# A change to a kernel

A Trainium2 kernel in Tile. Each change is traced through the code before it is run; then its result is given, and at the end why.

## The inputs

From the reference program:

~~~python
D_MODEL = 2048
BATCH = 1
SEQ = 256
DEPTH = 1
PLE_DIM = 256
M_HEADS = 4
M_QK_DIM = 128
M_V_DIM = 256
M_CONV = 4
M_CHUNK = 64
F_BIAS_LO = 3.0
F_BIAS_HI = 6.0
A_HEADS = 8
A_HEAD_DIM = 128
MOBA_BLOCK = 256
MOBA_TOPK = 3
A_QCHUNK = 16
ROPE_THETA = 500000.0
ROPE_DIM = A_HEAD_DIM // 4
D_FF = 4 * D_MODEL
EPS = 1e-6
M_QK_W = M_HEADS * M_QK_DIM
M_V_W = M_HEADS * M_V_DIM
A_W = A_HEADS * A_HEAD_DIM
SPLITS = (M_QK_W, M_QK_W, M_V_W, M_V_W, M_HEADS, M_HEADS, A_W, A_W, A_W, D_MODEL, D_MODEL)
IN_WIDTH = M_QK_W * 2 + M_V_W * 2 + M_HEADS * 2 + A_W * 3 + D_MODEL * 2
kernel_name = 'hybrid_mlstm_moba_block'
_first_inputs = setup_inputs
~~~

The reference program's inputs, by name, type and shape:

~~~text
x: float32 [1, 256, 2048]
p: float32 [1, 1, 256, 256]
positions: int32 [1, 256]
attn_norm: float32 [1, 2048]
w_in: float32 [1, 2048, 10248]
b_if: float32 [1, 2, 4]
conv_w: float32 [1, 4, 1024]
conv_b: float32 [1, 1024]
m_out_norm: float32 [1, 1024]
w_up_m: float32 [1, 1024, 2048]
w_up_a: float32 [1, 1024, 2048]
w_out: float32 [1, 2048, 2048]
mlp_norm: float32 [1, 2048]
w_ff1: float32 [1, 2048, 8192]
w_ff2: float32 [1, 8192, 2048]
ple_norm: float32 [1, 2048]
w_ple_gate: float32 [1, 2048, 2048]
w_ple_proj: float32 [1, 256, 2048]
final_norm: float32 [2048]
~~~

## The kernel

This version passes the check below.

~~~python
from contextlib import ExitStack
import numpy as np
import concourse.bass as bass
import concourse.tile as tile
from concourse import mybir
F32 = mybir.dt.float32
F32R = mybir.dt.float32r
I32 = mybir.dt.int32
AF = mybir.ActivationFunctionType
OP = mybir.AluOpType
AX = mybir.AxisListType
D = 2048
T = 256
FF = 8192
EPS = 1e-6
NEG = -3.0e38
MH, MQK, MV = 4, 128, 256
AH, DH = 8, 128
SCALE = 128 ** -0.5
OFF = dict(mq=0, mk=512, mv=1024, mo=2048, mi=3072, mf=3076, aq=3080, ak=4104, av=5128,
           gm=6152, ga=8200)
LOOK = 3
STAGE = 4
BEYOND = 0.4
HOP = 0.14
WARM = 10
ZBUFS = 6
C_G1, C_G2, C_G3, C_G4, C_CW, C_CB, C_MN, C_BIF = 0, 16, 32, 48, 64, 96, 104, 112
NCOL = 113
K_ID, K_CA, K_CB, K_FR, K_SG, NCON = 0, 128, 384, 768, 769, 770
def plan():
    g = []
    for n in range(2):
        g.append(("av", n))
    g += [("mq", 0), ("mk", 0), ("gate", 0), ("mv", 0), ("mv", 1), ("mo", 0), ("mo", 1)]
    for n in range(2):
        g += [("aq", n), ("ak", n)]
    for n in range(4):
        g += [("gm", n), ("um", n)]
    for n in range(4):
        g += [("ga", n), ("ua", n)]
    for n in range(4):
        g.append(("wo", n))
    for j in range(4):
        g += [("f1", 4 * j + n) for n in range(4)] + [("f2", 4 * j + n) for n in range(4)]
    for n in range(4):
        g += [("pp", n), ("pg", n)]
    return g
def pack_weights(w_in, w_up_m, w_up_a, w_out, w_ff1, w_ff2, w_pg, w_pp):
    def rows(w):
        return w.reshape(-1, 2, 128, 512).transpose(0, 2, 1, 3).reshape(-1, 128, 1024)
    def tiles(w):
        t = w.reshape(w.shape[0] // 128, 128, -1, 128).transpose(2, 0, 1, 3)
        return t.reshape(-1, 8, 128, 128).transpose(0, 2, 1, 3).reshape(-1, 128, 1024)
    out = []
    for name, n in plan():
        c = slice(512 * n, 512 * n + 512)
        if name == "gate":
            w = np.zeros((D, 128), np.float32)
            w[:, 0:4] = w_in[:, OFF["mi"]:OFF["mi"] + 4]
            w[:, 32:36] = w_in[:, OFF["mf"]:OFF["mf"] + 4]
        elif name in OFF:
            o = OFF[name] + 512 * n
            w = w_in[:, o:o + 512]
        elif name == "um":
            w = w_up_m[:, c]
        elif name == "ua":
            w = w_up_a[:, c]
        elif name == "wo":
            w = w_out[:, c]
        elif name == "f1":
            w = w_ff1[:, c]
        elif name == "f2":
            j, m = divmod(n, 4)
            w = w_ff2[2048 * j:2048 * j + 2048, 512 * m:512 * m + 512]
        elif name == "pg":
            w = w_pg[:, c]
        else:
            w = w_pp[:, c]
        out.append(rows(w) if name in ("av", "mv") else tiles(w))
    return np.concatenate(out)
class Block:
    def __init__(self, ctx, tc, aps):
        self.tc, self.nc, self.d = tc, tc.nc, aps
        E = ctx.enter_context
        self.cp = E(tc.tile_pool(name="const", bufs=1))
        self.sp = E(tc.tile_pool(name="stage", bufs=STAGE))
        self.wp = E(tc.tile_pool(name="w", bufs=LOOK + 1))
        self.bp = E(tc.tile_pool(name="blk", bufs=36))
        self.gp = E(tc.tile_pool(name="g4", bufs=11))
        self.tp = E(tc.tile_pool(name="tmp", bufs=2))
        self.ps = E(tc.tile_pool(name="ps", bufs=8, space=bass.MemoryType.PSUM))
        self.t = {"act": 0.0, "dve": 0.0, "pe": 0.0}
        self.when = {}
        self.last = 0.0
        self.forcing = False
        self.now = 0
        self.tasks = []
        self.done = set()
        self.open = 0
        self.inside = {}
        self.forced = []
        self.rest = None
    @staticmethod
    def span(ap):
        lo = ap.offset % ap.ap[0][0]
        return lo, lo + sum(st * (n - 1) for st, n in ap.ap[1:]) + 1
    def ready(self, *aps):
        r = 0.0
        for ap in aps:
            if hasattr(ap, "ap"):
                lo, hi = self.span(ap)
                for a, b, t in self.when.get(ap.name, ()):
                    if a < hi and lo < b:
                        r = max(r, t)
        return r
    def take(self, eng, cost, out, *ins):
        end = max(self.t[eng], self.ready(*ins)) + cost
        self.t[eng] = end
        lo, hi = self.span(out)
        old = self.when.get(out.name, ())
        self.when[out.name] = [w for w in old if not (lo <= w[0] and w[1] <= hi)]
        self.when[out.name].append((lo, hi, end + HOP))
        self.last = max(self.last, end + HOP)
    @staticmethod
    def n(ap):
        r = 1
        for s in ap.shape[1:]:
            r *= s
        return r
    def act(self, out, in_, func, **kw):
        aps = [v for v in kw.values() if hasattr(v, "ap")]
        self.take("act", (self.n(out) + 112 * (1 + len(aps))) / 1200, out, in_, *aps)
        self.nc.scalar.activation(out, in_, func, **kw)
    def copy(self, out, in_):
        self.take("act", (self.n(out) + 112) / 1200, out, in_)
        self.nc.scalar.copy(out, in_)
    def tcopy(self, out, in_):
        self.take("dve", (self.n(out) + 66) / 960, out, in_)
        self.nc.vector.tensor_copy(out, in_)
    def tt(self, out, a, b, op):
        self.take("dve", (self.n(out) + 66) / 960, out, a, b)
        self.nc.vector.tensor_tensor(out, a, b, op=op)
    def ts(self, out, a, s1, s2, op0, op1=None):
        self.take("dve", (self.n(out) + 66) / 960, out, a, s1, s2)
        if op1 is None:
            self.nc.vector.tensor_scalar(out, a, s1, None, op0)
        else:
            self.nc.vector.tensor_scalar(out, a, s1, s2, op0, op1)
    def stt(self, out, a, s, b, op0, op1):
        self.take("dve", (self.n(out) + 120) / 960, out, a, s, b)
        self.nc.vector.scalar_tensor_tensor(out, a, s, b, op0, op1)
    def scan(self, out, a, b, op0, op1):
        self.take("dve", (self.n(out) + 66) / 960, out, a, b)
        self.nc.vector.tensor_tensor_scan(out, a, b, 0.0, op0, op1)
    def rowmax(self, out, in_):
        self.take("dve", (self.n(in_) + 66) / 960, out, in_)
        self.nc.vector.reduce_max(out, in_, axis=AX.X)
    def shuffle(self, out, in_, mask):
        self.take("dve", (self.n(out) + 66) / 960, out, in_)
        self.nc.vector.stream_shuffle(out, in_, mask)
    def recip(self, out, in_):
        self.take("dve", (8 * self.n(out) + 66) / 960, out, in_)
        self.nc.vector.reciprocal(out, in_)
    def mm(self, out, lhsT, rhs, start=True, stop=True):
        passes = 1 if rhs.dtype == F32R else 4
        self.take("pe", passes * max(0.026, self.n(rhs) / 2400 + 0.0025), out, lhsT, rhs)
        self.nc.tensor.matmul(out, lhsT=lhsT, rhs=rhs, start=start, stop=stop)
    def flip(self, out, in_, ident):
        self.take("pe", 0.218, out, in_)
        self.nc.tensor.transpose(out, in_, ident)
    def spawn(self, gen, front=False):
        t = [gen, 0, 0.0]
        if front:
            self.tasks.insert(0, t)
        else:
            self.tasks.append(t)
    def advance(self, t):
        self.last = 0.0
        try:
            w = next(t[0])
            t[1] = self.now + (w or 0)
            if self.last:
                t[2] = self.last
        except StopIteration:
            self.tasks.remove(t)
    def side(self):
        lim = self.t["pe"] + BEYOND
        while True:
            busy = max(self.t["act"], self.t["dve"] + (1.14 if self.rest else 0.0))
            can = [t for t in self.tasks if t[1] <= self.now and t[2] <= lim]
            if busy >= lim or not can:
                return
            base = min(self.t["act"], self.t["dve"])
            self.advance(min(can, key=lambda t: max(t[2], base)))
            lim = self.t["pe"] + BEYOND
    def force(self, what):
        self.forced.append((self.now, what))
        assert self.tasks, what
        self.forcing = True
        for t in list(self.tasks):
            if t in self.tasks:
                self.advance(t)
        self.forcing = False
    def wait(self, *keys):
        while not all(k in self.done for k in keys):
            yield 1
    def settle(self, *aps):
        while self.ready(*aps) > self.t["pe"] and not self.forcing:
            yield 1
    def bank(self):
        while self.open >= 3:
            yield 1
        self.open += 1
        return self.new_bank()
    def enter(self, kind, limit=2):
        while self.inside.get(kind, 0) >= limit:
            yield 1
        self.inside[kind] = self.inside.get(kind, 0) + 1
    def leave(self, kind):
        self.inside[kind] -= 1
    def free(self):
        self.open -= 1
    def split(self, blk, src, gain=None):
        if gain is None:
            self.copy(blk[:, 0:T], src)
            self.tt(blk[:, T:], src, blk[:, 0:T].bitcast(F32), OP.subtract)
        else:
            self.act(blk[:, 0:T], src, AF.Copy, scale=gain)
            self.stt(blk[:, T:], src, gain, blk[:, 0:T].bitcast(F32), OP.mult, OP.subtract)
    def splits(self, blks, srcs, gains=None):
        prev = None
        for i in range(len(blks) + 1):
            if i < len(blks):
                b, s, g = blks[i], srcs[i], gains[i] if gains else None
                if g is None:
                    self.copy(b[:, 0:T], s)
                else:
                    self.act(b[:, 0:T], s, AF.Copy, scale=g)
            if prev is not None:
                b, s, g = prev
                if g is None:
                    self.tt(b[:, T:], s, b[:, 0:T].bitcast(F32), OP.subtract)
                else:
                    self.stt(b[:, T:], s, g, b[:, 0:T].bitcast(F32), OP.mult, OP.subtract)
            prev = (b, s, g)
            yield
    def blk(self):
        return self.bp.tile([128, 512], F32R, name="blk")
    def dma(self, i):
        if i >= self.nchunk:
            return
        t = self.sp.tile([128, 1024], F32, name="wst")
        self.stage[i] = t
        self.nc.sync.dma_start(out=t, in_=self.d["w"][i])
    def prep(self, i):
        if i >= self.nchunk:
            return
        s = self.stage.pop(i)
        h = self.wp.tile([128, 1024], F32R, name="wh")
        l = self.wp.tile([128, 1024], F32R, name="wl")
        self.t["act"] = max(self.t["act"], self.t["pe"])
        self.copy(h, s)
        self.w[i] = (h, l)
        self.rest = (l, s, h)
    def prep_rest(self, i):
        if self.rest:
            l, s, h = self.rest
            self.tt(l, s, h.bitcast(F32), OP.subtract)
            self.rest = None
            self.dma(i + STAGE)
    def load_x(self, q, a, b):
        self.nc.sync.dma_start(out=self.x[q][:, a:b], in_=self.d["x"][:, 4 * q + a:4 * q + b])
    def warm_up(self):
        t = self.ps.tile([128, 512], F32, name="acc")
        for _ in range(WARM):
            self.mm(t[:, 0:128], self.ones, self.ones)
    def xt(self, k):
        return self.x[k // 4][:, k % 4]
    def square_in(self, key, src):
        sq = self.tp.tile([128, T], F32, name="sq", bufs=3)
        self.act(sq, src, AF.Square)
        yield
        if key not in self.acc:
            self.acc[key] = self.tp.tile([128, T], F32, name="nacc", bufs=1)
            self.tcopy(self.acc[key], sq)
        else:
            self.tt(self.acc[key], self.acc[key], sq, OP.add)
        self.summed[key] = self.summed.get(key, 0) + 1
    def rsqrt(self, y, v):
        s = self.tp.tile(list(v.shape), F32, name="rs_s")
        self.act(s, v, AF.Sqrt)
        self.recip(y, s)
        self.stt(s, y, -0.5, y, OP.mult, OP.mult)
        self.tt(s, s, v, OP.mult)
        self.stt(y, s, 1.5, y, OP.add, OP.mult)
    def spread(self, col):
        rd = self.tp.tile([128, 2, 128], F32, name="rd", bufs=2)
        self.tt(rd, self.ident[:, None, :].broadcast_to([128, 2, 128]),
                col[:, :, None].broadcast_to([128, 2, 128]), OP.mult)
        return rd
    def stats(self, key):
        while self.summed.get(key, 0) < 16:
            yield 1
        acc = self.acc[key]
        yield from self.settle(acc)
        ps = yield from self.bank()
        for b in range(2):
            self.mm(ps[:, b:b + 1], acc[:, 128 * b:128 * b + 128], self.ones[:, 0:1])
        yield
        v = self.tp.tile([128, 2], F32, name="st_v")
        self.ts(v, ps[:, 0:2], 1.0 / D, EPS, OP.mult, OP.add)
        y = self.cp.tile([128, 2], F32, name=f"r{key}")
        self.rsqrt(y, v)
        self.rcol[key] = y
        rd = self.spread(y)
        yield
        yield from self.settle(rd)
        self.mm(ps[:, 256:512], self.ones, rd.rearrange("p b t -> p (b t)"))
        if key == 4:
            self.rb[key] = ps[:, 256:512]
            return
        yield
        rb = self.tp.tile([128, T], F32, name="rb")
        self.copy(rb, ps[:, 256:512])
        self.free()
        self.rb[key] = rb
        self.done.add(f"rb{key}")
    def by_token(self, g4, key):
        self.tt(g4, g4, self.rb[key][:, None, :].broadcast_to([128, 4, T]), OP.mult)
    def gather(self, dst, ps):
        lo = self.tp.tile([128, T], F32, name="lo", bufs=4)
        self.copy(lo, ps[:, T:512])
        self.tt(dst, ps[:, 0:T], lo, OP.add)
    def new4(self):
        return self.gp.tile([128, 4, T], F32, name="g4")
    def evac_v(self, name, n, ps):
        for b in range(2):
            t = self.bp.tile([128, 512], F32, name="blk")
            self.copy(t, ps[b])
            self.val[name, n, b] = t
        self.spawn(self.scale_v(name, n), front=True)
    def evac(self, name, n, m, ps):
        if name == "gate":
            g = self.tp.tile([128, T], F32, name="gates", bufs=1)[0:36]
            lo = self.tp.tile([128, T], F32, name="lo", bufs=4)
            self.copy(lo[0:36], ps[0:36, T:512])
            self.tt(g, ps[0:36, 0:T], lo[0:36], OP.add)
            self.spawn(self.gates(g), front=True)
        elif name in ("wo", "f2"):
            k = 4 * (n % 4) + m
            x = self.xt(k)
            self.tt(x, x, ps[:, 0:T], OP.add)
            self.tt(x, x, ps[:, T:512], OP.add)
            if name == "wo":
                self.spawn(self.next_operand(2, C_G2, k), front=True)
            elif n >= 12:
                self.spawn(self.next_operand(3, C_G3, k), front=True)
        elif name in ("f1", "pg"):
            while self.inside.get("z", 0) >= ZBUFS:
                self.force((name, n, m))
            self.inside["z"] = self.inside.get("z", 0) + 1
            z = self.tp.tile([128, T], F32, name="z", bufs=ZBUFS)
            self.gather(z, ps)
            self.spawn((self.hidden if name == "f1" else self.ple)(4 * n + m, z), front=True)
        else:
            if m == 0:
                self.val[name, n] = self.new4()
            g4 = self.val[name, n]
            if name == "pp":
                self.copy(g4[:, m], ps[:, 0:T])
            else:
                self.gather(g4[:, m], ps)
            if name == "ua":
                self.spawn(self.merge_a(n, m), front=True)
            elif m == 3 and name != "pp":
                self.spawn({"mq": self.conv, "mk": self.conv, "aq": self.rope, "ak": self.rope,
                            "mo": self.sigm, "gm": self.sigm, "ga": self.sigm,
                            "um": self.merge_m}[name](name, n))
    def col(self, c):
        return self.cols[:, c:c + 1]
    def first_stats(self):
        for k in range(16):
            yield from self.square_in(1, self.xt(k))
            yield
        yield from self.stats(1)
    def halves(self, blk, src, gain=None):
        if gain is None:
            self.copy(blk[:, 0:T], src)
            yield
            self.tt(blk[:, T:], src, blk[:, 0:T].bitcast(F32), OP.subtract)
        else:
            self.act(blk[:, 0:T], src, AF.Copy, scale=gain)
            yield
            self.stt(blk[:, T:], src, gain, blk[:, 0:T].bitcast(F32), OP.mult, OP.subtract)
    def next_operand(self, key, gain, k):
        blk = self.blk()
        yield from self.halves(blk, self.xt(k), self.col(gain + k))
        self.opd[f"u{key}"][k] = blk
        yield
        yield from self.square_in(key, self.xt(k))
        if k == 15:
            yield
            yield from self.stats(key)
    def hidden(self, k, z):
        yield from self.wait("rb2")
        self.tt(z, z, self.rb[2], OP.mult)
        self.stt(z, z, 0.0, z, OP.max, OP.mult)
        yield
        blk = self.blk()
        yield from self.halves(blk, z)
        self.inside["z"] -= 1
        self.opd["hid", k // 16][k % 16] = blk
    def tables(self):
        yield 5
        tab = self.new4()
        pos = tab[0:32, 0].bitcast(I32)
        self.nc.sync.dma_start(out=pos, in_=self.d["pos"].broadcast_to([32, T]))
        yield 2
        ang, n = tab[0:32, 1], tab[0:32, 2]
        self.tcopy(ang, pos)
        self.ts(ang, ang, self.con[0:32, K_FR:K_FR + 1], None, OP.mult)
        self.ts(n, ang, float(np.float32(1.0 / (2.0 * np.pi))), 12582912.0, OP.mult, OP.add)
        self.ts(n, n, -12582912.0, None, OP.add)
        yield
        c1, c2, c3 = 6.25, 0.03125, 0.0019350051879882812
        for c in (c1, c2, c3, 2.0 * np.pi - c1 - c2 - c3):
            self.stt(ang, n, -float(c), ang, OP.mult, OP.add)
        yield
        pi = float(np.nextafter(np.float32(np.pi), np.float32(0)))
        self.ts(ang, ang, pi, -pi, OP.min, OP.max)
        self.sin = self.cp.tile([32, T], F32, name="sin")
        self.cos = self.cp.tile([32, T], F32, name="cos")
        self.act(self.sin, ang, AF.Sin)
        self.act(n, ang, AF.Sin, scale=0.5)
        self.act(n, n, AF.Square)
        self.ts(self.cos, n, -2.0, 1.0, OP.mult, OP.add)
        self.ts(self.sin, self.sin, self.con[0:32, K_SG:K_SG + 1], None, OP.mult)
        self.done.add("rot")
    def scale_v(self, name, n):
        yield from self.wait("rb1")
        for b in range(2):
            t = self.val[name, n, b]
            self.act(t, t, AF.Copy, scale=self.rcol[1][:, b:b + 1])
            yield
        self.done.add(f"{name}{n}")
    def rope(self, name, n):
        yield from self.wait("rb1", "rot")
        g4 = self.val[name, n]
        self.by_token(g4, 1)
        yield
        r = g4[0:32]
        sh = self.new4()[0:32]
        mask = [(i + 16) % 32 for i in range(32)]
        self.shuffle(sh, r, mask)
        yield
        self.tt(sh, sh, self.sin[:, None, :].broadcast_to([32, 4, T]), OP.mult)
        yield
        self.tt(r, r, self.cos[:, None, :].broadcast_to([32, 4, T]), OP.mult)
        yield
        self.tt(r, r, sh, OP.add)
        self.done.add(f"{name}{n}")
        if name == "ak":
            for h in range(4 * n, 4 * n + 4):
                self.spawn(self.attend(h))
    def sigm(self, name, n):
        yield from self.wait("rb1")
        self.by_token(self.val[name, n], 1)
        yield
        yield from self.wait("mem")
        self.act(self.val[name, n], self.val[name, n], AF.Sigmoid)
        self.done.add(f"{name}{n}")
    def conv(self, name, n):
        yield from self.wait("rb1")
        g4 = self.val[name, n]
        self.by_token(g4, 1)
        yield
        a4 = self.new4()
        t0 = 0 if name == "mq" else 4
        w = lambda m, j: self.col(C_CW + 4 * (t0 + m) + j)
        for m in range(4):
            self.act(a4[:, m], g4[:, m], AF.Identity, scale=w(m, 3), bias=self.col(C_CB + t0 + m))
        yield
        for m in range(4):
            for s in (1, 2, 3):
                self.stt(a4[:, m, s:], g4[:, m, 0:T - s], w(m, 3 - s), a4[:, m, s:], OP.mult, OP.add)
            yield
        self.act(g4, a4, AF.Sigmoid)
        yield
        self.stt(a4.rearrange("p m t -> p (m t)"), a4.rearrange("p m t -> p (m t)"),
                 1.0 if name == "mq" else SCALE, g4.rearrange("p m t -> p (m t)"),
                 OP.mult, OP.mult)
        self.val[name, n] = a4
        self.done.add(name)
    def gates(self, g):
        yield from self.wait("rb1", "mq", "mk")
        rows = self.new4()
        self.tt(g, g, self.rb[1][0:36], OP.mult)
        yield
        self.nc.scalar.preload_act_table_set("natural_log_exp_and_others")
        ii, ff, ab, F = (rows[0:4, k] for k in range(4))
        self.act(ii, g[0:4], AF.Identity, bias=self.cols[0:4, C_BIF:C_BIF + 1])
        self.act(ff, g[32:36], AF.Identity, bias=self.cols[32:36, C_BIF:C_BIF + 1])
        yield
        self.act(ab, ff, AF.Abs)
        self.act(ab, ab, AF.Exp, scale=-1.0)
        self.act(ab, ab, AF.Ln, bias=1.0)
        yield
        self.stt(ab, ff, 0.0, ab, OP.min, OP.subtract)
        self.scan(F, self.ones4, ab, OP.mult, OP.add)
        u, M = ii, ff
        self.tt(u, ii, F, OP.subtract)
        yield
        self.scan(M, u, u, OP.max, OP.max)
        self.tt(F, F, M, OP.add)
        self.ts(M, M, -1.0, None, OP.mult)
        yield
        yield from self.settle(u, F)
        ps = yield from self.bank()
        for b in range(2):
            c = slice(128 * b, 128 * b + 128)
            self.flip(ps[:, 4 * b:4 * b + 4], u[:, c], self.ident[0:4, 0:4])
            self.flip(ps[:, 8 + 4 * b:12 + 4 * b], F[:, c], self.ident[0:4, 0:4])
        yield
        self.ucol = self.cp.tile([128, 8], F32, name="ucol")
        self.emcol = self.cp.tile([128, 8], F32, name="emcol")
        self.tcopy(self.ucol, ps[:, 0:8])
        self.act(self.emcol, ps[:, 8:16], AF.Exp, scale=-1.0)
        self.free()
        self.nM = M
        self.den = self.cp.tile([128, 8], F32, name="den")
        self.msq = self.cp.tile([128, 8], F32, name="msq")
        self.num = {}
        for h in range(MH):
            self.spawn(self.memory(h))
        self.spawn(self.read_out())
    def memory(self, h):
        yield from self.wait("mv0" if h < 2 else "mv1")
        yield from self.enter("mem")
        q, k = self.val["mq", 0][:, h], self.val["mk", 0][:, h]
        yield from self.settle(self.nM, q, k)
        bc = yield from self.bank()
        self.mm(bc[:, 0:256], self.ident[0:4, h:h + 1].broadcast_to([4, 128]), self.nM)
        yield
        dm = self.tp.tile([128, 384], F32, name="dm")
        self.tt(dm[:, 0:256], bc[:, 0:256], self.maskA, OP.add)
        self.tt(dm[:, 256:384], bc[:, 128:256], self.maskA[:, 0:128], OP.add)
        self.free()
        yield
        self.act(dm[:, 0:256], dm[:, 0:256], AF.Exp, bias=self.ucol[:, h:h + 1])
        self.act(dm[:, 256:384], dm[:, 256:384], AF.Exp, bias=self.ucol[:, 4 + h:5 + h])
        st = yield from self.bank()
        self.mm(st[:, 0:256], k[:, 0:128], q)
        self.mm(st[:, 256:384], k[:, 128:256], q[:, 128:256])
        yield
        self.tt(dm, st[:, 0:384], dm, OP.mult)
        self.free()
        yield
        yield from self.settle(dm)
        nm = yield from self.bank()
        v = [self.val["mv", h // 2, b] for b in range(2)]
        for f in range(2):
            c = slice(256 * (h % 2) + 128 * f, 256 * (h % 2) + 128 * f + 128)
            self.mm(nm[:, 256 * f:256 * f + 256], v[0][:, c], dm[:, 0:256], stop=False)
            self.mm(nm[:, 256 * f + 128:256 * f + 256], v[1][:, c], dm[:, 256:384], start=False)
        d = yield from self.bank()
        one = self.ones[:, 0:1]
        self.mm(d[:, 0:1], dm[:, 0:128], one)
        self.mm(d[:, 1:2], dm[:, 128:256], one, stop=False)
        self.mm(d[:, 1:2], dm[:, 256:384], one, start=False)
        yield
        sq = self.tp.tile([128, 512], F32, name="nsq")
        self.act(sq, nm, AF.Square)
        nu = self.bp.tile([128, 512], F32, name="blk")
        self.tcopy(nu, nm)
        self.num[h] = nu
        self.free()
        yield
        self.tt(sq[:, 0:256], sq[:, 0:256], sq[:, 256:512], OP.add)
        yield
        yield from self.settle(sq)
        for b in range(2):
            self.mm(d[:, 2 + b:3 + b], sq[:, 128 * b:128 * b + 128], one)
        yield
        self.tcopy(self.den[:, 2 * h:2 * h + 2], d[:, 0:2])
        self.tcopy(self.msq[:, 2 * h:2 * h + 2], d[:, 2:4])
        self.free()
        self.done.add(f"mem{h}")
        self.leave("mem")
    def read_out(self):
        yield from self.wait(*[f"mem{h}" for h in range(MH)])
        w = lambda k: self.tp.tile([128, 8], F32, name=k, bufs=1)
        nd, t, rr = w("ro_n"), w("ro_t"), w("ro_r")
        self.act(nd, self.den, AF.Abs)
        self.tt(nd.rearrange("p (h b) -> p h b", b=2), nd.rearrange("p (h b) -> p h b", b=2),
                self.emcol.rearrange("p (b h) -> p h b", b=2), OP.max)
        self.ts(nd, nd, 3.0e38, None, OP.min)
        self.recip(nd, nd)
        self.stt(t, self.msq, 1.0 / MV, nd, OP.mult, OP.mult)
        self.tt(t, t, nd, OP.mult)
        self.ts(t, t, EPS, None, OP.add)
        self.rsqrt(rr, t)
        self.tt(rr, rr, nd, OP.mult)
        self.done.add("mem")
        yield
        yield from self.wait("mo0", "mo1")
        for h in range(MH):
            rd = self.spread(rr[:, 2 * h:2 * h + 2])
            yield
            yield from self.settle(rd)
            ps = yield from self.bank()
            self.mm(ps[:, 0:256], self.ones, rd.rearrange("p b t -> p (b t)"))
            yield
            for f in range(2):
                k = 2 * h + f
                a = self.tp.tile([128, T], F32, name="hmt", bufs=2)
                self.stt(a, self.num[h][:, 256 * f:256 * f + 256], self.col(C_MN + k),
                         ps[:, 0:256], OP.mult, OP.mult)
                self.tt(a, a, self.val["mo", k // 4][:, k % 4], OP.mult)
                self.opd["hm"][k] = self.blk()
                self.split(self.opd["hm"][k], a)
                if f:
                    self.free()
                yield
    def attend(self, h):
        n, m = divmod(h, 4)
        q, k = self.val["aq", n][:, m], self.val["ak", n][:, m]
        yield from self.enter("att")
        yield from self.settle(q, k)
        ps = yield from self.bank()
        self.mm(ps[:, 0:128], q[:, 0:128], k[:, 0:128])
        self.mm(ps[:, 128:384], q[:, 128:256], k)
        yield
        s = self.tp.tile([128, 384], F32, name="as")
        self.tt(s, ps[:, 0:384], self.maskB, OP.add)
        self.free()
        mx = self.tp.tile([128, 4], F32, name="amx")
        self.rowmax(mx[:, 0:1], s[:, 0:128])
        self.rowmax(mx[:, 1:2], s[:, 128:384])
        self.ts(mx[:, 0:2], mx[:, 0:2], -SCALE, None, OP.mult)
        yield
        for b, c in enumerate((slice(0, 128), slice(128, 384))):
            self.act(s[:, c], s[:, c], AF.Exp, scale=SCALE, bias=mx[:, b:b + 1],
                     accum_out=mx[:, 2 + b:3 + b])
        yield
        self.recip(mx[:, 2:4], mx[:, 2:4])
        self.ts(s[:, 0:128], s[:, 0:128], mx[:, 2:3], None, OP.mult)
        self.ts(s[:, 128:384], s[:, 128:384], mx[:, 3:4], None, OP.mult)
        yield
        yield from self.settle(s)
        tr = yield from self.bank()
        for b in range(3):
            c = slice(128 * b, 128 * b + 128)
            self.flip(tr[:, c], s[:, c], self.ident)
        yield
        pt = self.tp.tile([128, 384], F32, name="apt")
        self.copy(pt, tr[:, 0:384])
        self.free()
        yield
        yield from self.settle(pt)
        o = yield from self.bank()
        c = slice(128 * m, 128 * m + 128)
        self.mm(o[:, 0:256], self.val["av", n, 0][:, c], pt[:, 0:256], stop=False)
        self.mm(o[:, 128:256], self.val["av", n, 1][:, c], pt[:, 256:384], start=False)
        yield
        self.opd["ha"][h] = self.blk()
        self.split(self.opd["ha"][h], o[:, 0:T])
        self.free()
        self.leave("att")
    def merge_m(self, name, n):
        yield from self.wait(f"gm{n}")
        m4 = self.val["um", n]
        self.tt(m4, m4, self.val.pop(("gm", n)), OP.mult)
        self.done.add(f"um{n}")
    def merge_a(self, n, m):
        yield from self.wait(f"ga{n}", f"um{n}")
        a = self.val["ua", n][:, m]
        self.tt(a, a, self.val["ga", n][:, m], OP.mult)
        self.tt(a, a, self.val["um", n][:, m], OP.add)
        yield
        blk = self.blk()
        yield from self.halves(blk, a)
        self.opd["mg"][4 * n + m] = blk
    def ple(self, k, z):
        yield from self.wait("rb3")
        self.tt(z, z, self.rb[3], OP.mult)
        yield
        self.act(z, z, AF.Sigmoid)
        yield
        x = self.xt(k)
        self.tt(z, z, self.val["pp", k // 4][:, k % 4], OP.mult)
        self.tt(x, x, z, OP.add)
        self.inside["z"] -= 1
        yield
        yield from self.square_in(4, x)
        self.act(x, x, AF.Copy, scale=self.col(C_G4 + k))
    def load_p(self):
        pin = self.new4()
        self.nc.sync.dma_start(out=pin[:, 0:2], in_=self.d["p"])
        yield 4
        for k in range(2):
            self.opd["p"][k] = self.blk()
            self.split(self.opd["p"][k], pin[:, k])
            yield
    def operand(self, name, n):
        return {"um": "hm", "ua": "ha", "wo": "mg", "f1": "u2", "f2": ("hid", n // 4),
                "pg": "u3", "pp": "p"}.get(name, "u1")
    @staticmethod
    def depth(name):
        return {"um": 8, "ua": 8, "pp": 2}.get(name, 16)
    def units(self, name, c):
        if name in ("av", "mv"):
            return [(0, 2 * c), (0, 2 * c + 1)]
        return [divmod(8 * c + u, self.depth(name)) for u in range(8)]
    def new_bank(self):
        return self.ps.tile([128, 512], F32, name="acc")
    def run(self):
        nc, d = self.nc, self.d
        groups = plan()
        chunks = []
        for name, n in groups:
            c = {"gate": 2, "um": 4, "ua": 4, "pp": 1}.get(name, 8)
            chunks += [(name, n, i, c) for i in range(c)]
        self.nchunk = len(chunks)
        assert self.nchunk == d["w"].shape[0]
        self.stage, self.w, self.val, self.acc, self.rb, self.rcol = {}, {}, {}, {}, {}, {}
        self.summed = {}
        self.opd = {k: {} for k in ("u1", "u2", "u3", "hm", "ha", "mg", "p")}
        for j in range(4):
            self.opd["hid", j] = {}
        self.ones = self.cp.tile([128, 128], F32, name="ones")
        nc.vector.memset(self.ones, 1.0)
        self.warm_up()
        nc.scalar.preload_act_table_set("sqrt_and_others")
        self.x = {q: self.new4() for q in range(4)}
        t = self.sp.tile([128, 1024], F32, name="wst")
        self.stage[0] = t
        self.load_x(0, 0, 1)
        self.cols = self.cp.tile([128, NCOL], F32, name="cols")
        nc.scalar.dma_start(out=self.cols, in_=d["cols"])
        nc.sync.dma_start(out=t[:, 0:512], in_=d["w"][0][:, 0:512])
        self.load_x(0, 1, 2)
        nc.sync.dma_start(out=t[:, 512:1024], in_=d["w"][0][:, 512:1024])
        self.load_x(0, 2, 4)
        for q in range(1, 4):
            self.dma(q)
            self.load_x(q, 0, 4)
        self.con = self.cp.tile([128, NCON], F32, name="con")
        self.ident = self.con[:, K_ID:K_ID + 128]
        self.maskA = self.con[:, K_CA:K_CA + 256]
        self.maskB = self.con[:, K_CB:K_CB + 384]
        self.ones4 = self.cp.tile([4, T], F32, name="ones4")
        nc.vector.memset(self.ones4, 1.0)
        def load_u(k):
            self.opd["u1"][k] = self.blk()
            self.split(self.opd["u1"][k], self.xt(k), self.col(C_G1 + k))
        s, h, l = self.stage.pop(0), *(self.wp.tile([128, 1024], F32R, name=k) for k in ("wh", "wl"))
        self.w[0] = (h, l)
        for k in range(2):
            load_u(k)
            c = slice(512 * k, 512 * k + 512)
            self.copy(h[:, c], s[:, c])
            self.tt(l[:, c], s[:, c], h[:, c].bitcast(F32), OP.subtract)
        self.dma(STAGE)
        for i in range(1, LOOK):
            self.prep(i)
            load_u(2 * i)
            self.prep_rest(i)
            load_u(2 * i + 1)
        self.spawn(self.first_stats())
        self.spawn(self.tables())
        banks = {}
        for i, (name, n, c, nch) in enumerate(chunks):
            self.now = i
            if 2 * i + 7 < 16:
                load_u(2 * i + 6)
                load_u(2 * i + 7)
            if c == 0 and name == "ua":
                self.x[n] = self.new4()
                self.load_x(n, 0, 4)
            if i == 2:
                nc.sync.dma_start(out=self.con, in_=d["con"])
            if c == 0 and (name, n) == ("f2", 8):
                self.spawn(self.load_p())
            self.prep(i + LOOK)
            h, l = self.w.pop(i)
            src = self.opd[self.operand(name, n)]
            units, out = self.units(name, c), []
            for m, k in units:
                while k not in src:
                    self.force((name, n, c))
            if name in ("av", "mv"):
                if c == 0:
                    banks = [self.new_bank() for _ in range(2)]
                order = [(u, p, b) for u in range(2) for p in range(3) for b in range(2)]
                if c == nch - 1:
                    order = [(u, p, b) for b in range(2) for u in range(2) for p in range(3)]
                for u, p, b in order:
                    k = units[u][1]
                    wt = (h, h, l)[p][:, 512 * u:512 * u + 512]
                    o = T * (p == 1) + 128 * b
                    self.mm(banks[b], src[k][:, o:o + 128], wt, start=k == 0 and p == 0,
                            stop=k == 15 and p == 2)
                if c == nch - 1:
                    out.append((self.evac_v, name, n, banks))
            else:
                nk = self.depth(name)
                for u, (m, k) in enumerate(units):
                    if k == 0:
                        ps = self.new_bank()
                    wc = slice(128 * u, 128 * u + 128)
                    a = src[k]
                    if name == "pp":
                        self.mm(ps[:, 0:T], h[:, wc], a[:, 0:T], start=k == 0, stop=False)
                        self.mm(ps[:, 0:T], h[:, wc], a[:, T:], start=False, stop=False)
                    else:
                        self.mm(ps, h[:, wc], a, start=k == 0, stop=False)
                    self.mm(ps[:, 0:T], l[:, wc], a[:, 0:T], start=False, stop=k == nk - 1)
                    if k == nk - 1:
                        out.append((self.evac, name, n, m, ps))
            self.side()
            self.prep_rest(i + LOOK)
            for f, *args in out:
                f(*args)
        while self.tasks:
            self.force("end")
        self.finish()
    def finish(self):
        self.forcing = True
        for _ in self.stats(4):
            pass
        for k, n in ((0, 1), (1, 1), (2, 2), (4, 4), (8, 4), (12, 4)):
            t = self.x[k // 4][:, k % 4:k % 4 + n]
            self.tt(t, t, self.rb[4][:, None, :].broadcast_to([128, n, T]), OP.mult)
            self.nc.sync.dma_start(out=self.d["out"][:, k:k + n], in_=t)
def body(tc, aps):
    with ExitStack() as ctx:
        b = Block(ctx, tc, aps)
        ctx.enter_context(tc.manual_schedule())
        b.run()
        return b
def lay_out(x, p, positions, attn_norm, w_in, b_if, conv_w, conv_b, m_out_norm, w_up_m, w_up_a,
            w_out, mlp_norm, w_ff1, w_ff2, ple_norm, w_ple_gate, w_ple_proj, final_norm):
    f = np.float32
    tiles = lambda v: np.asarray(v).reshape(-1, 128).T
    feat = lambda a: np.ascontiguousarray(
        np.asarray(a).T.reshape(-1, 128, T).transpose(1, 0, 2))
    bif = np.zeros((128, 1), f)
    bif[0:4, 0] = np.asarray(b_if)[0, 0]
    bif[32:36, 0] = np.asarray(b_if)[0, 1]
    cw = np.asarray(conv_w)[0].reshape(4, 8, 128).transpose(2, 1, 0).reshape(128, 32)
    cols = np.concatenate([tiles(attn_norm), tiles(mlp_norm), tiles(ple_norm), tiles(final_norm),
                           cw, tiles(conv_b), tiles(m_out_norm), bif], axis=1)
    con = np.zeros((128, NCON), f)
    con[:, K_ID:K_ID + 128] = np.eye(128, dtype=f)
    i = np.arange(128)
    con[:, K_CA:K_CA + 128][i[None, :] < i[:, None]] = NEG
    con[:, K_CB:K_CB + 128][i[None, :] > i[:, None]] = NEG
    con[:, K_CB + 256:K_CB + 384][i[None, :] > i[:, None]] = NEG
    con[0:32, K_FR] = f(500000.0) ** (-(np.arange(32) % 16).astype(f) * f(2.0) / f(32.0))
    con[0:16, K_SG], con[16:32, K_SG] = -1.0, 1.0
    c = np.ascontiguousarray
    return {
        "x": feat(np.asarray(x)[0]), "p": feat(np.asarray(p)[0, 0]),
        "pos": c(np.asarray(positions).reshape(1, T)), "cols": c(cols), "con": con,
        "w": pack_weights(*[np.asarray(w)[0] for w in (w_in, w_up_m, w_up_a, w_out, w_ff1, w_ff2,
                                                       w_ple_gate, w_ple_proj)]),
    }
def kernel(**inputs):
    import concourse.bacc as _bacc
    import concourse.tile as _tile
    from concourse.bass_utils import run_bass_kernel_spmd as _run
    nc = _bacc.Bacc("TRN2", target_bir_lowering=False, num_devices=1)
    arrays = lay_out(**inputs)
    aps = {n: nc.dram_tensor(n, a.shape, mybir.dt.from_np(a.dtype), kind="ExternalInput").ap()
           for n, a in arrays.items()}
    aps["out"] = nc.dram_tensor("out_0_dram", (128, 16, T), F32, kind="ExternalOutput").ap()
    with _tile.TileContext(nc) as tc:
        body(tc, aps)
    r = _run(nc, [arrays], core_ids=[0])
    out = np.asarray(r.results[0]["out_0_dram"])
    return np.ascontiguousarray(out.transpose(1, 0, 2).reshape(D, T).T)[None]
~~~

## The check

Each version is built for the chip and then run in the instruction-level simulator with its race detector on. The run must end, and the outputs must be finite and agree with the reference within bounds. A version can fail by a data race, a semaphore race, a deadlock, NaN or inf, wrong values, a read of memory that it has not written, or a refusal by the build. The simulator fills memory that was never written with NaN and refuses most reads of bytes that still belong to an earlier tile. Tile gives a tile its slot at its first write; tiles of one tag take their slots in the order in which the code first writes them, while other ready work may be reordered; a deadlock over slots is found when the kernel is built.

## Change 1, to the kernel above

~~~diff
--- before.py
+++ after.py
@@ -20,7 +20,7 @@
 OFF = dict(mq=0, mk=512, mv=1024, mo=2048, mi=3072, mf=3076, aq=3080, ak=4104, av=5128,
            gm=6152, ga=8200)
 LOOK = 3
-STAGE = 4
+STAGE = 3
 BEYOND = 0.4
 HOP = 0.14
 WARM = 10
@@ -78,7 +78,8 @@
         else:
             w = w_pp[:, c]
         out.append(rows(w) if name in ("av", "mv") else tiles(w))
-    return np.concatenate(out)
+    a = np.concatenate(out)
+    return np.ascontiguousarray(a.reshape(-1, 2, 128, 1024).transpose(0, 2, 1, 3))
 class Block:
     def __init__(self, ctx, tc, aps):
         self.tc, self.nc, self.d = tc, tc.nc, aps
@@ -86,8 +87,8 @@
         self.cp = E(tc.tile_pool(name="const", bufs=1))
         self.sp = E(tc.tile_pool(name="stage", bufs=STAGE))
         self.wp = E(tc.tile_pool(name="w", bufs=LOOK + 1))
-        self.bp = E(tc.tile_pool(name="blk", bufs=36))
-        self.gp = E(tc.tile_pool(name="g4", bufs=11))
+        self.bp = E(tc.tile_pool(name="blk", bufs=34))
+        self.gp = E(tc.tile_pool(name="g4", bufs=10))
         self.tp = E(tc.tile_pool(name="tmp", bufs=2))
         self.ps = E(tc.tile_pool(name="ps", bufs=8, space=bass.MemoryType.PSUM))
         self.t = {"act": 0.0, "dve": 0.0, "pe": 0.0}
@@ -228,47 +229,38 @@
         else:
             self.act(blk[:, 0:T], src, AF.Copy, scale=gain)
             self.stt(blk[:, T:], src, gain, blk[:, 0:T].bitcast(F32), OP.mult, OP.subtract)
-    def splits(self, blks, srcs, gains=None):
-        prev = None
-        for i in range(len(blks) + 1):
-            if i < len(blks):
-                b, s, g = blks[i], srcs[i], gains[i] if gains else None
-                if g is None:
-                    self.copy(b[:, 0:T], s)
-                else:
-                    self.act(b[:, 0:T], s, AF.Copy, scale=g)
-            if prev is not None:
-                b, s, g = prev
-                if g is None:
-                    self.tt(b[:, T:], s, b[:, 0:T].bitcast(F32), OP.subtract)
-                else:
-                    self.stt(b[:, T:], s, g, b[:, 0:T].bitcast(F32), OP.mult, OP.subtract)
-            prev = (b, s, g)
-            yield
     def blk(self):
         return self.bp.tile([128, 512], F32R, name="blk")
-    def dma(self, i):
+    def dma(self, p):
+        if 2 * p >= self.nchunk:
+            return
+        t = self.sp.tile([128, 2, 1024], F32, name="wst")
+        self.stage[p] = t
+        if p:
+            self.nc.sync.dma_start(out=t, in_=self.d["w"][p])
+    def load_w(self, p, a, b):
+        t = self.stage[p].rearrange("p c n -> p (c n)")
+        src = self.d["w"][p].rearrange("p c n -> p (c n)")
+        self.nc.sync.dma_start(out=t[:, a:b], in_=src[:, a:b])
+    def prep(self, i, parts=1):
         if i >= self.nchunk:
             return
-        t = self.sp.tile([128, 1024], F32, name="wst")
-        self.stage[i] = t
-        self.nc.sync.dma_start(out=t, in_=self.d["w"][i])
-    def prep(self, i):
-        if i >= self.nchunk:
-            return
-        s = self.stage.pop(i)
+        s = self.stage[i // 2][:, i % 2]
         h = self.wp.tile([128, 1024], F32R, name="wh")
         l = self.wp.tile([128, 1024], F32R, name="wl")
-        self.t["act"] = max(self.t["act"], self.t["pe"])
-        self.copy(h, s)
         self.w[i] = (h, l)
         self.rest = (l, s, h)
+        self.t["act"] = max(self.t["act"], self.t["pe"])
+        if parts == 1:
+            self.copy(h, s)
     def prep_rest(self, i):
         if self.rest:
             l, s, h = self.rest
             self.tt(l, s, h.bitcast(F32), OP.subtract)
             self.rest = None
-            self.dma(i + STAGE)
+            if i % 2:
+                del self.stage[i // 2]
+                self.dma(i // 2 + STAGE)
     def load_x(self, q, a, b):
         self.nc.sync.dma_start(out=self.x[q][:, a:b], in_=self.d["x"][:, 4 * q + a:4 * q + b])
     def warm_up(self):
@@ -449,16 +441,15 @@
         g4 = self.val[name, n]
         self.by_token(g4, 1)
         yield
-        r = g4[0:32]
-        sh = self.new4()[0:32]
         mask = [(i + 16) % 32 for i in range(32)]
-        self.shuffle(sh, r, mask)
-        yield
-        self.tt(sh, sh, self.sin[:, None, :].broadcast_to([32, 4, T]), OP.mult)
-        yield
-        self.tt(r, r, self.cos[:, None, :].broadcast_to([32, 4, T]), OP.mult)
-        yield
-        self.tt(r, r, sh, OP.add)
+        for m in range(4):
+            r = g4[0:32, m]
+            sh = self.tp.tile([32, T], F32, name="sh")
+            self.shuffle(sh, r, mask)
+            self.tt(r, r, self.cos, OP.mult)
+            self.tt(sh, sh, self.sin, OP.mult)
+            self.tt(r, r, sh, OP.add)
+            yield
         self.done.add(f"{name}{n}")
         if name == "ak":
             for h in range(4 * n, 4 * n + 4):
@@ -686,6 +677,8 @@
         self.tt(z, z, self.rb[3], OP.mult)
         yield
         self.act(z, z, AF.Sigmoid)
+        if k == 15:
+            self.nc.scalar.preload_act_table_set("sqrt_and_others")
         yield
         x = self.xt(k)
         self.tt(z, z, self.val["pp", k // 4][:, k % 4], OP.mult)
@@ -722,7 +715,7 @@
             c = {"gate": 2, "um": 4, "ua": 4, "pp": 1}.get(name, 8)
             chunks += [(name, n, i, c) for i in range(c)]
         self.nchunk = len(chunks)
-        assert self.nchunk == d["w"].shape[0]
+        assert self.nchunk == 2 * d["w"].shape[0]
         self.stage, self.w, self.val, self.acc, self.rb, self.rcol = {}, {}, {}, {}, {}, {}
         self.summed = {}
         self.opd = {k: {} for k in ("u1", "u2", "u3", "hm", "ha", "mg", "p")}
@@ -733,18 +726,19 @@
         self.warm_up()
         nc.scalar.preload_act_table_set("sqrt_and_others")
         self.x = {q: self.new4() for q in range(4)}
-        t = self.sp.tile([128, 1024], F32, name="wst")
-        self.stage[0] = t
+        self.dma(0)
         self.load_x(0, 0, 1)
         self.cols = self.cp.tile([128, NCOL], F32, name="cols")
         nc.scalar.dma_start(out=self.cols, in_=d["cols"])
-        nc.sync.dma_start(out=t[:, 0:512], in_=d["w"][0][:, 0:512])
+        self.load_w(0, 0, 512)
         self.load_x(0, 1, 2)
-        nc.sync.dma_start(out=t[:, 512:1024], in_=d["w"][0][:, 512:1024])
+        self.load_w(0, 512, 1024)
         self.load_x(0, 2, 4)
+        self.load_w(0, 1024, 2048)
         for q in range(1, 4):
-            self.dma(q)
             self.load_x(q, 0, 4)
+            if q < STAGE:
+                self.dma(q)
         self.con = self.cp.tile([128, NCON], F32, name="con")
         self.ident = self.con[:, K_ID:K_ID + 128]
         self.maskA = self.con[:, K_CA:K_CA + 256]
@@ -754,14 +748,14 @@
         def load_u(k):
             self.opd["u1"][k] = self.blk()
             self.split(self.opd["u1"][k], self.xt(k), self.col(C_G1 + k))
-        s, h, l = self.stage.pop(0), *(self.wp.tile([128, 1024], F32R, name=k) for k in ("wh", "wl"))
-        self.w[0] = (h, l)
+        self.prep(0, 2)
+        l, s, h = self.rest
+        self.rest = None
         for k in range(2):
             load_u(k)
             c = slice(512 * k, 512 * k + 512)
             self.copy(h[:, c], s[:, c])
             self.tt(l[:, c], s[:, c], h[:, c].bitcast(F32), OP.subtract)
-        self.dma(STAGE)
         for i in range(1, LOOK):
             self.prep(i)
             load_u(2 * i)
~~~

### Trace

1. The diff, in order.
   - `STAGE` goes from 4 to 3.
   - `pack_weights` returns pairs of chunks, [pairs, 128, 2, 1024].
   - `blk` bufs go from 36 to 34 and `g4` bufs from 11 to 10.
   - The generator `splits` is deleted.
   - `dma(p)` loads a pair into an 8 KiB `wst` tile. `load_w` loads pieces of one. `prep` reads `stage[i // 2][:, i % 2]`. `prep_rest` drops and refills a pair on odd i.
   - `rope` works per head with a new tmp tag `sh`, [32, 256].
   - `ple` preloads a table set at k == 15.
   - The size assert and the prologue loads change, and `prep(0, 2)` replaces the hand-made first chunk.

2. Pairing. Chunks: av 16, mq 8, mk 8, gate 2, mv 16, mo 16 give 66; aq and ak 32 give 98; gm and um 48 give 146; ga and ua 48 give 194; wo 32 gives 226; f1 and f2 256 give 482; pp 4 and pg 32 give 518. That is even, so the reshape is legal and the assert sees 2 * 259. Transpose (0, 2, 1, 3) puts the partition first, so `[:, i % 2]` is chunk i. This closes.

3. Staging. Is every pair written before it is read, in the right slot?
   - Pair 0: `dma(0)` writes nothing; `load_w` covers 0:512, 512:1024 and 1024:2048, all before `prep(0, 2)`.
   - Pairs 1 and 2 are loaded in the `for q` loop.
   - `prep_rest(1)` deletes pair 0 and calls `dma(3)`, after the copies and subtracts of chunks 0 and 1. `prep_rest(2)` does nothing with the stage.
   - At main i = 0, `prep(3)` reads pair 1 and `prep_rest(3)` calls `dma(4)`.
   - Middle: i = 100 prepares 103 from pair 51, then calls `dma(54)`.
   - Last: i = 514 prepares 517 from pair 258, and `dma(261)` returns. Afterwards `self.rest` is None.
   - Three slots hold three pairs at each point. This closes.

4. Space. The net change is stage +8192, blk -4096, g4 -4096, sh +2048, so +2048 bytes. The sum, with 32-byte padding:
   - const: 512 + 480 + 3104 + 1024 + 128 + 2048 + 128 = 7424;
   - stage 24576; w 32768; blk 34 * 2048 = 69632; g4 10 * 4096 = 40960;
   - tmp: sq 3072, nacc 1024, rs_s 64, rd 2048, st_v 64, rb 2048, lo 4096, gates 1024, z 6144, sh 2048, dm 3072, nsq 4096, ro 96, hmt 2048, as 3072, amx 64, apt 3072 = 37152.

   The total is 212512. The Trainium skill's SBUF page gives 224 KiB less 16 KiB, or 212992. It fits with a few hundred bytes left. This is tight, but nothing printed takes the rest.

5. `rope`. The shuffle reads `g4[0:32, m]` before the in-place multiply by cos, and Tile tracks that order. `sin` and `cos` are [32, 256], written before `rot` is done. The operands are all in SBUF at partition 0. The values equal the old ones. This closes.

6. The table preload in `ple` at k == 15 stands after that task's Sigmoid. A sibling's Sigmoid could follow, but the ScalarE page of the Trainium skill says a compiler pass puts a load before every activation that needs one. At worst this costs time.

7. `g4` with 10 slots. Through ak1 the live tiles can be the two conv outputs, `rows`, mo0, mo1, aq0, ak0, aq1, ak1: nine. gm0 would make ten if the memory tasks lagged badly, and um0 cannot be written before all `hm` exist, which frees the first five. The removed `sh` took a slot in this range. By ua3 the count is x 4 plus um3, ga3, ua3. Late: x 4 and pp 4, plus the short-lived pin. No certain excess is found.

8. `blk` with 34 slots. What is live, by last reader, not by dictionary?
   - `operand` returns "u1" for av, mq, mk, gate, mv, mo, aq, ak, gm and ga. So all 16 u1 blocks are read last in group ga3.
   - `ha` (8 blocks) is read by ua0 to ua3, depth 8, so all 8 live until ua3.
   - `hm` (8) is last read in um3, chunk 145.
   - `merge_a(n, m)` creates `mg[4n + m]` as a new blk, read only by wo.

   Around the attends: 16 u1 + 8 hm + 7 ha + 2 av = 33 at most once num is gone. That fits.

9. The order in `plan` is ga0, ua0, ga1, ua1, ga2, ua2, ga3, ua3. By hand:
   - after ua0: 16 + 8 + 4 = 28;
   - after ua1: 32;
   - after ua2: 16 + 8 + 12 = 36, against 34 slots. The old pool had exactly 36.

   Could the last two merges come late enough to find a slot? ua2 is chunks 178 to 181, evacuating one m each. `merge_a(2, m)` is spawned at the front and needs only `ga2` and `um2`; the sigmoid for ga2 takes two steps from chunk 178. ga3 is chunks 182 to 189. Its units are `divmod(8 * c + u, 16)`, so m = 3 runs at c = 6 and 7, and no u1 block has its last read before chunk 188. A chunk holds the PE for 8 * (0.216 + 0.109) = 2.6 us, while `prep` costs ACT 0.95 us and `prep_rest` costs DVE 1.14 us. `side` therefore has room, and the merges are issued by about chunk 183 or 184.

10. What does the 35th block do? Its first write is the ACT copy in `halves`, `self.copy(blk[:, 0:T], src)`. It needs a slot freed by a matmul of chunk 188 or later, or of ua3. After it on ACT stand the `self.copy(h, s)` copies of `prep` for the following chunks (i + 3), which chunk 187 and later need as `h[:, wc]`. The VectorE and ScalarE queues are strict FIFO by the Trainium skill's PSUM page, and `tc.manual_schedule()` keeps the written order. ACT waits for the PE to reach chunk 188, and the PE waits for ACT's weight copies: a cycle over slots. No other tile can free a slot, since hm, av, mv and num are already gone and wo, the reader of mg, lies later.

11. Later peak: during f2 8 to 11, u2 16 + hid 16 + p 2 = 34, which just fits. The limit is broken only at ua2 and ga3.

12. Weighing. Pairing, staging, rope, preload and space close, the last by a few hundred bytes. The `g4` cut leaves a small doubt. The `blk` cut meets 36 live blocks before any u1 or ha block can be released, with weight copies queued behind the waiting write. The forecast is a slot deadlock, found when the kernel is built.

Verdict before the run: it deadlocks (chance of passing: 7 in 100).

### Result

The version deadlocked.

~~~text
DeadlockException: Deadlock detected!
Tile blk_5045 (needed by I-5046, InstTensorCopy from kernel.py::138) is waiting for a slot of tag 'blk' (without tag= or offset=, a tile's tag is its name) of pool 'blk' (bufs=34); all of that tag's slots are held by blk_117, blk_122, blk_130, blk_136, blk_142, blk_146, blk_149, blk_152, blk_175, blk_178, blk_197, blk_200, blk_222, blk_225, blk_244, blk_247, blk_2917, blk_2980, blk_3094, blk_3160, blk_3306, blk_3403, blk_3527, blk_3589, blk_4421, blk_4423, blk_4425, blk_4427, blk_4731, blk_4733, blk_4735, blk_4737, blk_5041, blk_5043.
Tile wst_5079 (needed by I-5080, InstDMACopy from kernel.py::240) is waiting for a slot of tag 'wst' (without tag= or offset=, a tile's tag is its name) of pool 'stage' (bufs=3); all of that tag's slots are held by wst_4910, wst_4966, wst_5020.
If the tiles on a line above must be live at the same time, raise bufs= for their tag or give some of them another tag.
  line 872, in kernel: with _tile.TileContext(nc) as tc:
~~~

## Trying a fix

Steps 9 and 10 found it: blk_5045 is a merge block of group 2, the 35th block. The 34 holders are 16 u1 (blk_117 to blk_247), 8 ha (blk_2917 to blk_3589) and ten mg blocks. The waiting wst_5079 follows. Running ga3 before ua2 ends the u1 reads first.

~~~diff
--- before.py
+++ after.py
@@ -38,6 +38,7 @@
     for n in range(4):
         g += [("gm", n), ("um", n)]
-    for n in range(4):
+    for n in range(2):
         g += [("ga", n), ("ua", n)]
+    g += [("ga", 2), ("ga", 3), ("ua", 2), ("ua", 3)]
     for n in range(4):
         g.append(("wo", n))
~~~

Until ga3 ends, blk holds 16 u1 + 8 ha + 8 mg = 32; afterwards 8 + 16. The packed weights follow plan, and 518 chunks stay even. The g4 count reaches 10 if group 2's merges lag into ua3: x 4, um 2, ga 2, ua 2. A later blk peak is exactly 34, with p beside u2 and hid. Space is unchanged at 212512 bytes. Tight counts are the remaining risk. Chance of passing: 85 in 100.

The patched version passed the check.

The run confirms that 34 `blk` slots and 10 `g4` slots suffice in the new group order; how many were live at once it does not show, and the patched version was not run on a chip. The patch cures the fault for the check and gives up only the order ga2, ua2, ga3, ua3. Raising `blk` to 36 instead would need 4096 bytes, against the few hundred left in step 4.

## Why change 1 failed

The rule comes from the code and the message: the live tiles of a tag must not exceed its `bufs` where the instructions that would free a slot stand behind the write that waits for one. Before the change `blk` had exactly the 36 slots that ua2 could fill while u1 and `ha` were still to be read. The change took two of them and left the group order as it was.

On a chip. The build stops while the instructions are being ordered, so no program exists and nothing reaches a chip.

The trace in hindsight. The forecast was right. Steps 8 and 9 decided it by counting blocks by their last reader, and step 10 closed the cycle through the weight copies.

The open doubt of step 7 about `g4` at 10 is settled for the patched version, which builds with 10. The space of step 4 is the same there, and it fits. The later peak of 34 in step 11 lies in groups that the patch does not move, and the patched version passes them with 34 slots. Steps 9 and 10 estimated when the merges are issued, from the kernel's own cost figures; the message confirms the 34 holders and the wait of the 35th block, but does not give the chunk at which the merges are issued.

To carry over. When a change lowers a pool's `bufs`, count that tag's live tiles by their last reader, group by group, at the place where old operands are still read while new ones accumulate, and check what is written behind the first write that lacks a slot.
